# A change to a kernel

A Trainium2 kernel in raw Bass. Each change is traced through the code before it is run; then its result is given, and at the end why.

## The inputs

From the reference program:

~~~python
D_MODEL = 1024
BATCH = 1
SEQ = 256
DEPTH = 2
DEC_BATCH = 8
DEC_SEQ = 4
PAST_LEN = 2048
PAGE_SIZE = 128
N_EVEN = (DEPTH + 1) // 2
N_ODD = DEPTH // 2
CHUNK = 128
EPS = 1e-6
A_HEADS = 4
A_DK = 128
A_DV = 256
A_WIDTH = A_HEADS * A_DV
B_HEADS = 16
B_HEADDIM = 64
B_WIDTH = B_HEADS * B_HEADDIM
B_GROUPS = 2
B_STATE = 128
B_CONV = 4
B_CONV_DIM = B_WIDTH + 2 * B_GROUPS * B_STATE
C_HEADS = 8
C_DK = 128
C_DV = 256
C_WIDTH = C_HEADS * C_DV
ROPE_BASE = 10000.0
D_FF = 2816
FFN_CONV = 3
A_IN = 2 * A_HEADS * A_DK + A_WIDTH + 2 * A_HEADS + A_WIDTH
B_IN = B_WIDTH + B_CONV_DIM + B_HEADS
EVEN_IN = A_IN + B_IN
EVEN_MIX = A_WIDTH + B_WIDTH
ODD_IN = 2 * C_HEADS * C_DK + 2 * C_WIDTH
kernel_name = 'mlstm_ssd_retention_convffn_hybrid_step'
~~~

The reference program's inputs, by name, type and shape:

~~~text
x_prompt: float32 [1, 256, 1024]
x_sample: float32 [8, 4, 1024]
state_mlstm_C: float32 [1, 8, 4, 128, 256]
state_mlstm_n: float32 [1, 8, 4, 128]
state_mlstm_m: float32 [1, 8, 4]
state_ssd_conv: float32 [1, 8, 3, 1536]
state_ssd_h: float32 [1, 8, 16, 64, 128]
state_ret_S: float32 [1, 8, 8, 128, 256]
state_ffn_conv: float32 [2, 8, 2, 5632]
norm_mix_g: float32 [2, 1024]
norm_ffn_g: float32 [2, 1024]
norm_final_g: float32 [1024]
even_w_in: float32 [1, 1024, 5656]
mlstm_igate_b: float32 [1, 4]
mlstm_fgate_b: float32 [1, 4]
mlstm_norm_g: float32 [1, 1024]
ssd_conv_w: float32 [1, 4, 1536]
ssd_conv_b: float32 [1, 1536]
ssd_dt_bias: float32 [1, 16]
ssd_A_log: float32 [1, 16]
ssd_D: float32 [1, 16]
ssd_norm_g: float32 [1, 1024]
even_w_out: float32 [1, 2048, 1024]
odd_w_in: float32 [1, 1024, 6144]
ret_norm_g: float32 [1, 2048]
odd_w_out: float32 [1, 2048, 1024]
ffn_w_up: float32 [2, 1024, 5632]
ffn_conv_w: float32 [2, 3, 5632]
ffn_conv_b: float32 [2, 5632]
ffn_w_down: float32 [2, 2816, 1024]
~~~

## The kernel

This version passes the check below. Parts that the changes do not touch are left out, as marked.

~~~python
import math
from contextlib import ExitStack
import numpy as np
import concourse.bass as bass
from concourse import mybir
F32 = mybir.dt.float32
F32R = mybir.dt.float32r
ALU = mybir.AluOpType
ACT = mybir.ActivationFunctionType
P = 128
D = 1024
KD = D // P
TP, NB, TS = 256, 8, 4
NS = NB * TS
T = TP + NS
EPS = 1e-6
AH, AV = 4, 256
CH, CV = 8, 256
BH, BP, BG = 16, 64, 2
HG = BH // BG
GW = HG * BP
KSCALE = P ** -0.5
FF = 2816
KF = FF // P
XB = 12
W1, W2 = 3, 2
# ... lines 27 to 32 stand in the diff
LOG_GAMMA = [math.log1p(-2.0 ** (-5.0 - h)) for h in range(CH)]
EVEN = [("q", i) for i in range(AH)] + [("k", i) for i in range(AH)] + [("v", i) for i in range(8)] \
    + [("gates", 0)] + [("og", i) for i in range(8)] + [("z", i) for i in range(8)] \
    + [("xbc", i) for i in range(XB)]
ODD = [("rq", i) for i in range(CH)] + [("rk", i) for i in range(CH)] + [("rv", i) for i in range(16)] \
    + [("rg", i) for i in range(16)]
UP = [("up", i) for i in range(2 * KF)]
OUT = [("out", i) for i in range(KD)]
PHASES = [("even", EVEN, KD), ("even_out", OUT, 16), ("up0", UP, KD), ("down0", OUT, KF),
          ("odd", ODD, KD), ("odd_out", OUT, 16), ("up1", UP, KD), ("down1", OUT, KF)]
def plan_tiles():
    tiles, start, at = [], {}, 0
    for phase, kinds, k in PHASES:
        start[phase] = len(tiles)
        for n, (kind, i) in enumerate(kinds):
            first = at + n * k
            if k == 2 * CHUNK:
                first = at + (n // 4) * 4 * k + (n % 4) * CHUNK
# ... lines 51 to 54 left out
TILES, START, CHUNKS = plan_tiles()
BY_DVE = ("gates", "out", "rq", "rk")
def place(t, k):
    K, first = TILES[t][3:]
# ... lines 59 to 63 left out
def parts():
    t = 0
    while t < len(TILES):
        K = TILES[t][3]
# ... lines 68 to 80 left out
JOBS = []
def _jobs():
    def job(name, by):
# ... lines 84 to 90 stand in the diff
            job("abc1", "act")
        front(kind, 0)
        for h in range(n):
            if kind == "a" and h + 2 < n:
                job(f"abc{h + 2}", "act")
            job(f"{kind}o0{h}", "act")
            job(f"{kind}o1{h}", "act")
# ... lines 98 to 109 stand in the diff
    def turned_back(kind, h):
        for i in range(2):
            job(f"{kind}yt{2 * h + i}", "dve")
    job("norm0", "act")
    for i in range(8):
        job(f"v{i}", "dve")
    for name in ("col0", "col1", "adec", "sdec"):
        job(name, "dve")
    heads("a", AH, [f"xn{i}" for i in range(8)])
    for g in range(BG):
        job(f"bn{g}", "act")
    for g in range(BG):
        job(f"cb{g}", "dve")
    job("sbc0", "act")
    job("sbc1", "act")
# ... lines 125 to 131 stand in the diff
            job(f"su0.{h - SU0}", "dve")
    job("si1", "dve")
    job("sp0", "act")
    job("sp1", "act")
    for b in range(NB):
        job(f"su1.{b}", "dve")
    for i in range(8):
        job(f"sy{i}", "dve")
    for g in range(BG):
        job(f"sn{g}", "act")
    job("norm1", "act")
# ... lines 143 to 157 left out
CONST_W = _at
# ... lines 159 to 165 left out
VEC_W = _at
# ... lines 167 to 176 left out
def build(nc, xin, wts, consts, starts, vecs, sconv, fconv, c_in, r_in, h_in,
          y_out, c_out, cp_out, m_out, sconv_out, h_out, hp_out, r_out, rp_out, f_out):
    ctx = ExitStack()
    with ctx:
# ... lines 181 to 193 left out
        xT = keep.take("xT", [P, KD, T])
        hH = keep.take("hH", [P, KD, T], F32R)
        hL = keep.take("hL", [P, KD, T], F32R)
        hF = keep.take("hF", [P, KD, T])
# ... lines 198 to 200 left out
        cst = keep.take("cst", [P, CONST_W])
        vec = keep.take("vec", [P, VEC_W])
# ... lines 203 to 219 left out
        kg = att.take("kg", [P, 2, 2, P])
        kgm = att.take("kgm", [P, NB, P], F32R)
        at_num = att.at
        num = att.take("num", [P, 2, 3, AV + 1])
# ... lines 224 to 227 left out
        kgs = att.take("kgs", [P, P])
        kst = att.take("kst", [P, P], F32R)
        vst = att.take("vst", [P, AV + 2], F32R)
        stats = att.take("stats", [P, 3, 6])
        mv = att.take("mv", [P, 3, 2])
        sm = att.take("sm", [P, 8, 3])
# ... lines 234 to 244 left out
        even = Area(max(ml.at, y2.at))
        xbcT = even.take("xbcT", [P, XB, T])
        zT = even.take("zT", [P, 8, T])
        cols = even.take("cols", [P, 3, 2 * P])
# ... lines 249 to 282 left out
        yn = sd.take("yn", [P, 3, D])
# ... lines 284 to 293 left out
        def const(name):
            at, w = CONSTS[name]
            return cst[:, at:at + w]
# ... lines 297 to 302 left out
        bank = [ctx.enter_context(nc.psum_tensor(f"gemm{i}", [P, 512], F32)) for i in range(4)]
        mixb = [ctx.enter_context(nc.psum_tensor(f"mix{i}", [P, 512], F32)) for i in range(4)]
        def mb(name):
            return mixb[JOB[name] % 4]
        def sem(name):
            return ctx.enter_context(nc.semaphore(name))
        resets_in, kgm_ready, cm_ready = sem("resets_in"), sem("kgm_ready"), sem("cm_ready")
        x_in = [sem(f"x_in{i}") for i in range(2)]
        const_in, table_in, vec_in = sem("const_in"), sem("table_in"), sem("vec_in")
# ... lines 312 to 318 left out
        pst_out, fout_out, small_out, y_stored = (sem(n) for n in ("pst_out", "fout_out", "small_out", "y_stored"))
        act_step, dve_step, pool_step = sem("act_step"), sem("dve_step"), sem("pool_step")
        hi_ready, lo_ready, mid_read = sem("hi_ready"), sem("lo_ready"), sem("mid_read")
        gemm_done, mix_done = sem("gemm_done"), sem("mix_done")
        gemm_act, gemm_dve = sem("gemm_act"), sem("gemm_dve")
        mix_act, mix_dve = sem("mix_act"), sem("mix_dve")
# ... lines 325 to 330 left out
        var_ready, inv_ready, yn_ready = sem("var_ready"), sem("inv_ready"), sem("yn_ready")
        yhi_ready, ylo_ready = sem("yhi_ready"), sem("ylo_ready")
        xws_ready, exp2_ready, e_ready, xw_ready = (sem(n) for n in ("xws_ready", "exp2_ready", "e_ready", "xw_ready"))
        dec_ready, ynat_ready, bm_ready = sem("dec_ready"), sem("ynat_ready"), sem("bm_ready")
        zq_ready, sq2_ready, srs_ready, yg_ready = (sem(n) for n in ("zq_ready", "sq2_ready", "srs_ready", "yg_ready"))
        rope_ready, y_ready = sem("rope_ready"), sem("y_ready")
        ROW = [slice(i * NS, (i + 1) * NS) for i in range(3)]
        STACK = slice(0, 3 * NS)
        kst_hi, klo_ready = sem("kst_hi"), sem("klo_ready")
        vst_hi, vst_ready = sem("vst_hi"), sem("vst_ready")
        xt_ready, xst_hi, bst_hi = sem("xt_ready"), sem("xst_hi"), sem("bst_hi")
        class Steps:
            def __init__(self, eng, own_sem):
                self.eng, self.own, self.count, self.last = eng, own_sem, {}, None
            def do(self, ins, s=None):
                s = self.own if s is None else s
                self.count[s.name] = self.count.get(s.name, 0) + 1
                ins.then_inc(s, 1)
                self.last = (s, self.count[s.name])
            def settle(self):
                self.eng.wait_ge(*self.last)
# ... lines 352 to 355 left out
        def wait_job(eng, name):
            eng.wait_ge(mix_done, JOB[name] + 1)
        def wait_empty(eng, name):
            n = JOB[name]
            eng.wait_ge(mix_act if JOBS[n][1] == "act" else mix_dve, JOB_EMPTIED[n])
# ... lines 361 to 369 left out
            a = ap.unsqueeze(axis)
            return a.broadcast_to([*a.shape[:axis], n, *a.shape[axis + 1:]])
        YA = ((hH, hL), (YH, YL))
# ... lines 373 to 380 stand in the diff
            kind, h, _ = HEADS[hg]
            t = (c_out if out else c_in) if kind == "a" else (r_out if out else r_in)
            w = AV + 1 if kind == "a" else CV
            return t[h][:, 4 * x:4 * x + 4, :], w
        def state(n):
            return (st_a if HEADS[n // 2][0] == "a" else st_r)[n % SLOTS]
# ... lines 387 to 397 stand in the diff
                    c = at[0]
                    if c >= RING:
                        sp.wait_ge(lo_ready, c - RING + 1)
                    sp.dma_start(raw[:, c % RING, :], wts[c]).then_inc(raw_in[c % RING], 16)
                    at[0] += 1
            def load(n):
                if n >= SLOTS:
                    sp.wait_ge(st_out[n % SLOTS], 16 * (n // SLOTS))
                src, w = state_dram(n, False)
                sp.dma_start(state(n)[:, :, 0:w], src).then_inc(st_in[n % SLOTS], 16)
            def heads(kind, count, first, w):
                for h in range(count):
                    hg = first + h
                    wait_empty(sp, f"{kind}sp{h}")
                    sp.dma_start(cp_out[h] if kind == "a" else rp_out[h], pout[:, hg % 2, 0:w]).then_inc(pout_out[hg % 2], 16)
                    for x in range(2):
                        n = 2 * hg + x
                        wait_empty(sp, f"{kind}ss{h}.{4 * x + 3}")
                        dst, _ = state_dram(n, True)
                        sp.dma_start(dst, state(n)[:, :, 0:w]).then_inc(st_out[n % SLOTS], 16)
                    for n in range(2 * hg + SLOTS - 1, 2 * hg + SLOTS + 1):
                        if 2 * first + SLOTS <= n < 2 * (first + count):
                            load(n)
# ... lines 421 to 426 stand in the diff
            stream(16)
            for n in range(3):
                load(n)
            stream(E_OUT + 2 * RING)
            sp.wait_ge(silu_done, XB)
            sp.wait_ge(tail_done, XB)
# ... lines 433 to 435 left out
            sp.wait_ge(ylo_ready, 8)
            for i in range(SLOTS):
                sp.wait_ge(st_out[i], 16 * len(range(i, 2 * AH, SLOTS)))
            for i in range(2):
                sp.wait_ge(pout_out[i], 16 * (AH // 2))
            for n in range(SSLOTS):
                load_ssd(n)
            for n in range(BG * NB):
                g, b = divmod(n, NB)
                if n == NB:
                    for i in range(BG):
                        wait_empty(sp, f"sp{i}")
                        sp.dma_start(hp_out[:, i * GW:(i + 1) * GW], pst[:, i, :]).then_inc(pst_out, 16)
                wait_empty(sp, f"su{g}.{b}")
                sp.dma_start(h_out[b][:, g * GW:(g + 1) * GW], sts[n % SSLOTS]).then_inc(sts_out[n % SSLOTS], 16)
                m = n + SSLOTS - 2
                if SSLOTS <= m < BG * NB:
                    sp.wait_ge(sts_out[m % SSLOTS], 16)
                    load_ssd(m)
                if n == NB - 1:
                    for m in range(n + SSLOTS - 1, BG * NB):
                        sp.wait_ge(sts_out[m % SSLOTS], 16)
                        load_ssd(m)
            stream(R_IN + 16)
            for n in range(2 * AH, 2 * AH + SLOTS):
                load(n)
# ... lines 462 to 470 stand in the diff
            def tiles(ts, rhs, operand=None, k0=0, k1=None):
                K = TILES[ts[0]][3]
                k1 = K if k1 is None else k1
                for t in ts:
                    if t >= 4 and k0 == 0:
                        wait_tile_empty(pe, t - 4)
                for k in range(k0, k1):
                    if operand is not None:
                        pe.wait_ge(operand[0], operand[1] + k + 1)
                    for t in ts:
# ... lines 481 to 489 left out
                        last = mm(out, lo, xh, start=False, stop=(k == K - 1))
                        if k == K - 1:
                            last.then_inc(gemm_done, 1)
                        elif pos == CHUNK - 1:
                            last.then_inc(mid_read, 1)
# ... lines 495 to 502 left out
            def free_bank(name):
                n = JOB[name]
                assert n == turn_of[0], name
                turn_of[0] += 1
                if n >= 4:
                    wait_empty(pe, JOBS[n - 4][0])
                return mb(name)
            def norm(n):
                out = free_bank(f"norm{n}")[:, 0:T]
                for i in range(KD):
                    pe.wait_ge(sq_ready, KD * n + i + 1)
                    last = mm(out, ones, hF[:, i, :], start=(i == 0), stop=(i == KD - 1))
                last.then_inc(mix_done, 1)
            def normed(k):
                return hH[:, k, :], hL[:, k, :]
            def turn(name, src):
                out = free_bank(name)
                for g, (a, n) in enumerate(((0, P), (P, P), (TP, NS))):
                    last = nc.tensor.transpose(out[0:n, g * P:(g + 1) * P], src[:, a:a + n], ident)
                last.then_inc(mix_done, 1)
            def turn_back(name, src):
                out = free_bank(name)
                for g, (a, n) in enumerate(((0, P), (P, P), (TP, NS))):
                    last = nc.tensor.transpose(out[:, a:a + n], src(g)[0:n], ident[0:n, 0:n])
                last.then_inc(mix_done, 1)
# ... lines 528 to 531 left out
            def log_rows(name, rows, n, h):
                out = free_bank(name)
                one = ident[0:n, h:h + 1].broadcast_to([n, P])
                mm(out[:, 0:BLK], identR[:], drop[:], start=True, stop=False)
                mm(out[:, 0:TP], one, rows[0:n, 0:TP], start=False, stop=False)
                mm(out[:, TP:BLK], one, rows[0:n, P:T], start=False, stop=True).then_inc(mix_done, 1)
            def row_max(h):
                log_rows(f"abc{h}", nM, AH, h)
            def front(kind, h, qk):
                q, k = qk(h)
                if kind == "r":
                    pe.wait_ge(rope_ready, CH + h + 1)
                out = free_bank(f"{kind}sc{h}")
                scores(out, k, q).then_inc(mix_done, 1)
# ... lines 546 to 558 stand in the diff
                    ahead()
                out = free_bank(f"{kind}oi{h}")
                pe.wait_ge(qm_ready, hg + 1)
                for b in range(NB):
                    n = 2 * hg + b // 4
                    pe.wait_ge(st_in[n % SLOTS], 16 * (n // SLOTS + 1))
                    last = mm(out[0:NS, 0:w], qTm[:, hg % 2, b, :], state(n)[:, b % 4, 0:w],
                              start=(b == 0), stop=(b == NB - 1))
# ... lines 567 to 580 stand in the diff
                    turn_back(f"{kind}yt{2 * h + i}", lambda g: num[:, hg % 2, g, i * P:(i + 1) * P])
            def heads(kind, n, first, qk, va, w):
                for h in range(n):
                    if kind == "a" and h + 2 < n:
                        row_max(h + 2)
                    middle(kind, h, first + h, lambda g: va(g, h), w, (lambda: front(kind, h + 1, qk)) if h + 1 < n else None)
            def ffn(l):
                norm(2 * l + 1)
                t0 = START[f"up{l}"]
                tiles([t0, t0 + 1], normed, (xlo_ready, KD * (2 * l + 1)))
# ... lines 591 to 597 left out
            def gate_columns():
# ... lines 599 to 602 left out
                for h in range(AH):
                    last = mm(out[:, h * NB:(h + 1) * NB], ident[0:AH, h:h + 1].broadcast_to([AH, P]),
                              rsm[0:AH, 2, 0:NB], start=True, stop=True)
                last.then_inc(mix_done, 1)
                out = free_bank("sdec")
                mm(out[:, 0:NB * BH], ones[0:BH, :], dg[0:BH, :, :].rearrange("p b h -> p (b h)"),
                   start=True, stop=True).then_inc(mix_done, 1)
            pe.wait_ge(const_in, 16)
# ... lines 611 to 631 left out
            for g in range(BG):
                out = free_bank(f"cb{g}")
                scores(out, xbcT[:, 8 + g, :], xbcT[:, 10 + g, :]).then_inc(mix_done, 1)
            def say(h):
# ... lines 636 to 642 left out
                mm(out[0:NS, 2 * BP:3 * BP], e[0:NS, TP + P:BLK], x[0:NS, 2, :], start=True, stop=True)\
                    .then_inc(mix_done, 1)
# ... lines 645 to 648 left out
            def si(g):
                out = free_bank(f"si{g}")
                pe.wait_ge(cm_ready, 1)
                for b in range(NB):
                    n = g * NB + b
                    pe.wait_ge(sts_in[n % SSLOTS], 16 * (n // SSLOTS + 1))
                    last = mm(out[0:NS, :], cm[:, g, b, :], sts[n % SSLOTS], start=(b == 0), stop=(b == NB - 1))
                last.then_inc(mix_done, 1)
            def sp_(g):
                sl = slice(g * GW, (g + 1) * GW)
                out = free_bank(f"sp{g}")
                mm(out[:, :], bnat[:, 0, g, :], xdt[:, 0, sl], start=True, stop=False)
                mm(out[:, :], bnat[:, 1, g, :], xdt[:, 1, sl], start=False, stop=True).then_inc(mix_done, 1)
            def su(g, b):
                sl = slice(g * GW, (g + 1) * GW)
                out = free_bank(f"su{g}.{b}")
                mm(out[:, :], bm[STACK, b, g, :], xws[STACK, sl], start=True, stop=True).then_inc(mix_done, 1)
# ... lines 666 to 687 left out
            for g in range(BG):
                out = free_bank(f"sn{g}")
                for i in range(4):
                    pe.wait_ge(sq2_ready, 4 * g + i + 1)
                    last = mm(out[:, 0:T], ones, xbcT[:, 4 * g + i, :], start=(i == 0), stop=(i == 3))
                last.then_inc(mix_done, 1)
# ... lines 694 to 714 left out
        def _(eng):
# ... lines 716 to 718 left out
            def split(upto):
                while at[0] <= min(upto, CHUNKS - 1):
                    c = at[0]
                    eng.wait_ge(raw_in[c % RING], 16 * (c // RING + 1))
                    if c >= RING:
                        wait_read(eng, c - RING)
                    s.do(act(wh[:, c % RING, :], raw[:, c % RING, :], ACT.Copy), hi_ready)
                    at[0] += 1
# ... lines 727 to 730 left out
            eps = vec[:, VEC_W - 1:VEC_W]
            def log_and_exp():
                nc.scalar.preload_act_table_set("natural_log_exp_and_others")
            def norm(n):
                log_and_exp()
                if n:
                    eng.wait_ge(xlo_ready, KD * n)
# ... lines 738 to 742 left out
                for i in range(KD):
                    if n:
                        eng.wait_ge(x_ready, KD * (n - 1) + i + 1)
                    elif i % (KD // 2) == 0:
# ... lines 747 to 753 stand in the diff
                s.settle()
                s.do(act(rstd[:], rstd[:], ACT.Exp, scale=-0.5), rstd_ready)
                if n == 4:
                    return
                for i in range(KD):
                    eng.wait_ge(h_ready, KD * n + i + 1)
                    s.do(act(hH[:, i, :], hF[:, i, :], ACT.Copy), xhi_ready)
            def y_high(n, dst, src):
                s.do(act(dst, src, ACT.Copy), yhi_ready)
            def weights(kind, h, hg):
                sl = hg % 2
                if h >= 2:
                    wait_empty(eng, f"{kind}sc{h - 2}")
                if kind == "a":
                    wait_job(eng, f"abc{h}")
                    b = mb(f"abc{h}")
                    s.do(act(E[:, sl, 0:TP], b[:, 0:TP], ACT.Exp, bias=cols[:, 0, h:h + 1]))
                    s.do(act(E[:, sl, TP:TP + P], b[:, TP:TP + P], ACT.Exp, bias=cols[:, 1, h:h + 1]))
                    s.do(act(E[0:NS, sl, TP + P:BLK], b[0:NS, TP + P:BLK], ACT.Exp, bias=cols[0:NS, 2, h:h + 1]), mix_act)
                else:
                    s.do(act(E[:, sl, :], dist, ACT.Exp, scale=LOG_GAMMA[h]), exp_ready)
            def back(kind, h, Y):
                for i in range(2):
# ... lines 777 to 798 stand in the diff
                        wait_job(eng, f"{kind}o{g}{h}")
                        s.do(act(num[:, hg % 2, g, 0:w], mb(f"{kind}o{g}{h}")[:, 0:w], ACT.Copy), mix_act)
                    if hg >= 2:
# ... lines 802 to 808 stand in the diff
                    if hg == 0:
                        silu_x(XB - 2)
# ... lines 811 to 822 stand in the diff
                t0 = START[f"up{l}"]
                eng.wait_ge(zeroed, 4 + 2 * l)
                def silu(j):
# ... lines 826 to 829 left out
                def high(j):
                    eng.wait_ge(hid_ready, KF * l + j + 1)
                    s.do(act(HH[:, j, :], hidF[:, j % 3, :], ACT.Copy), hidhi_ready)
# ... lines 833 to 862 left out
            for t in range(T0, START["even_out"]):
# ... lines 864 to 892 left out
                elif kind == "og":
                    if i == 0:
                        eng.wait_ge(xlo_ready, KD)
# ... lines 896 to 898 left out
                elif kind == "xbc":
# ... lines 900 to 903 left out
                    s.do(act(p[:, W1:W1 + TP], b[:, 0:TP], ACT.Copy))
                    s.do(act(padded(p, W1)[:, :, W1:], smp(b), ACT.Copy), gemm_act)
                    if i >= 2:
                        silu_x(i - 2)
                if t == FRONT - 1:
                    log_and_exp()
# ... lines 910 to 915 stand in the diff
            for g in range(BG):
                wait_job(eng, f"bn{g}")
                b = mb(f"bn{g}")
                s.do(act(bnat[:, 0:2, g, :], b[:, 0:TP].rearrange("p (g n) -> p g n", g=2), ACT.Copy))
                s.do(act(bst[ROW[0], g, :], b[0:NS, TP:TP + P], ACT.Copy), bst_hi)
                s.do(act(bst[ROW[2], g, :], b[0:NS, TP:TP + P], ACT.Copy), bst_hi)
                s.do(act(bnat[0:NS, 2, g, :], b[0:NS, TP:TP + P], ACT.Copy), mix_act)
# ... lines 923 to 928 stand in the diff
                    wait_job(eng, f"say{h - 3}")
                b, x = mb(f"sbc{h}"), E2[:, h % 3, :]
                c = P + h
# ... lines 932 to 937 stand in the diff
            log_and_exp()
            for i in range(8):
                eng.wait_ge(zq_ready, i + 1)
                s.do(act(xbcT[:, i, :], zT[:, i, :], ACT.Square), sq2_ready)
            for g in range(BG):
                wait_job(eng, f"sn{g}")
                s.do(act(rst2[:, g, :], mb(f"sn{g}")[:, 0:T], ACT.Ln, scale=1.0 / GW, bias=eps), mix_act)
                s.settle()
                s.do(act(rst2[:, g, :], rst2[:, g, :], ACT.Exp, scale=-0.5), srs_ready)
# ... lines 947 to 954 left out
            for j in range(len(ODD)):
# ... lines 956 to 964 left out
                elif kind == "rg":
                    wait_tile(eng, t)
                    if i == 8:
                        eng.wait_ge(xlo_ready, 3 * KD)
# ... lines 969 to 976 left out
        def _(eng):
            s = Steps(eng, dve_step)
            do, settle = s.do, s.settle
            ts, tt, stt = nc.vector.tensor_scalar, nc.vector.tensor_tensor, nc.vector.scalar_tensor_tensor
            copy = nc.vector.tensor_copy
            at = [0]
            def split(upto):
                while at[0] <= min(upto, CHUNKS - 1):
                    c = at[0]
                    eng.wait_ge(hi_ready, c + 1)
                    if c >= RING:
                        wait_read(eng, c - RING)
                    do(tt(wl[:, c % RING, :], raw[:, c % RING, :], wh[:, c % RING, :].bitcast(F32), ALU.subtract), lo_ready)
                    at[0] += 1
# ... lines 991 to 997 stand in the diff
                        do(stt(out=hF[:, i, :], in0=xT[:, i, :], scalar=v(f"norm{n}", i), in1=rstd[:],
                               op0=ALU.mult, op1=ALU.mult), h_ready if n < 4 else y_ready)
                    if i and n < 4:
                        eng.wait_ge(xhi_ready, KD * n + i)
                        do(tt(hL[:, i - 1, :], hF[:, i - 1, :], hH[:, i - 1, :].bitcast(F32), ALU.subtract), xlo_ready)
            def out_tiles(phase, n):
                for i in range(KD):
                    t = START[phase] + i
                    split(last_chunk(t) + 3)
# ... lines 1007 to 1015 left out
            def column(s_, i, g):
                n = NS if g == 2 else P
                return cols[0:n, g, P * s_ + i:P * s_ + i + 1]
            def front(kind, h, hg):
                sl = hg % 2
                if kind == "a":
                    wait_empty(eng, f"abc{h}")
                else:
                    eng.wait_ge(exp_ready, h + 1)
                wait_job(eng, f"{kind}sc{h}")
                b = mb(f"{kind}sc{h}")
                do(stt(out=Sp[:, sl, 0:TP + P], in0=b[:, 0:TP + P], scalar=KSCALE, in1=E[:, sl, 0:TP + P],
# ... lines 1028 to 1064 stand in the diff
                for g in range(3):
                    do(nc.vector.bn_stats(out=stats[0:NS if g == 2 else P, g, :], in_=num[0:NS if g == 2 else P, sl, g, 0:CV]))
                if kind == "a":
                    den = num[:, sl, :, AV]
                    do(stt(out=sm[:, 0, :], in0=den, scalar=-1.0, in1=den, op0=ALU.mult, op1=ALU.max))
                settle()
                for g in range(3):
                    do(nc.vector.bn_aggr(out=mv[0:NS if g == 2 else P, g, :], in_=stats[0:NS if g == 2 else P, g, :]))
                if kind == "a":
                    do(tt(sm[:, 1, :], sm[:, 0, :], cols[:, :, 64 + h], ALU.max))
                    settle()
                    do(nc.vector.reciprocal(sm[:, 2, :], sm[:, 1, :]))
                    settle()
# ... lines 1078 to 1089 stand in the diff
                    n = NS if g == 2 else P
                    do(ts(num[0:n, sl, g, 0:CV], num[0:n, sl, g, 0:CV], mv[0:n, g, 0:1], sm[0:n, 7, g:g + 1],
                          ALU.subtract, ALU.mult), yn_ready if g == 2 else None)
            def back(kind, h):
                for i in range(2):
                    n = 2 * h + i
                    wait_job(eng, f"{kind}yt{n}")
                    if n >= 2:
                        eng.wait_ge(ylo_ready, (16 if kind == "r" else 0) + n - 1)
                    if kind == "a":
                        gate, gain = hF[:, n, :], v("ag", n)
                    else:
                        gate, gain = (gT[:, n, :] if n < 8 else hF[:, n - 8, :]), v("rg", n)
                    do(stt(out=yF[:, n % 2, :], in0=mb(f"{kind}yt{n}")[:, 0:T], scalar=gain, in1=gate,
# ... lines 1104 to 1117 stand in the diff
                do(ts(y, x[:, 0:width], taps[0], bias, ALU.mult, ALU.add))
                for j in range(1, len(taps)):
                    settle()
                    do(stt(out=y, in0=x[:, j:j + width], scalar=taps[j], in1=y, op0=ALU.mult, op1=ALU.add),
                       conv_done if j == len(taps) - 1 else None)
            def ffn(l):
                norm(2 * l + 1)
                t0 = START[f"up{l}"]
                for j in range(KF + 2):
# ... lines 1127 to 1137 left out
                    if 1 <= j <= KF:
                        p, sl = j - 1, (j - 1) % 2
# ... lines 1140 to 1152 left out
            def gate_rows(t):
# ... lines 1154 to 1185 left out
                first = smp(li)[:, :, 0]
# ... lines 1187 to 1277 left out
            def su(g, b_):
                x = sts[(g * NB + b_) % SSLOTS]
                if g and b_ % 2:
                    x3 = x.rearrange("p (h e) -> p h e", h=HG)
                    do(tt(x3, x3, bc(sdec[:, b_, g * HG:(g + 1) * HG], 2, BP), ALU.mult))
                wait_job(eng, f"su{g}.{b_}")
                if g and b_ % 2:
                    settle()
                else:
                    eng.wait_ge(dec_ready, NB + b_ // 2 + 1 if g else b_ + 1)
                do(tt(x, mb(f"su{g}.{b_}")[:, :], x, ALU.add), mix_dve)
            for h in range(BH + 1):
                if h < BH:
                    wait_empty(eng, f"sbc{h}")
                    x, c = E2[:, h % 3, :], cbm[:, h // HG, :]
                    for part in ((slice(0, P), slice(0, TP + P)), (slice(0, NS), slice(TP + P, BLK))):
# ... lines 1294 to 1310 stand in the diff
            si(1)
            add_si(1)
            for b_ in range(NB):
                su(1, b_)
            for i in range(8):
                wait_job(eng, f"sy{i}")
                do(stt(out=ty[:, i % 2, :], in0=xbcT[:, i, :], scalar=v("D", i), in1=mb(f"sy{i}")[:, 0:T],
                       op0=ALU.mult, op1=ALU.add), mix_dve)
# ... lines 1319 to 1327 left out
            out_tiles("even_out", 0)
# ... lines 1329 to 1355 left out
        def _(eng):
# ... lines 1357 to 1378 left out
            def queries(kind, h, hg, q):
                if hg >= 2:
                    kk, hh, _ = HEADS[hg - 2]
                    wait_job(eng, f"{kk}oi{hh}")
# ... lines 1383 to 1385 left out
            def back(kind, h, Y):
                for i in range(2):
                    n = 2 * h + i
                    eng.wait_ge(yhi_ready, (16 if kind == "r" else 0) + n + 1)
                    hi, lo = Y[n // 8]
                    do(tt(lo[:, n % 8, :], yF[:, n % 2, :], hi[:, n % 8, :].bitcast(F32), ALU.subtract), ylo_ready)
            def heads(kind, count, first, q, Y, w, values):
                queries(kind, 0, first, q(0))
                for h in range(count):
                    hg = first + h
                    eng.wait_ge(kst_hi, 2 * hg + 2)
                    settle()
                    do(tt(kst[ROW[1]], kgs[0:NS], kst[ROW[0]].bitcast(F32), ALU.subtract), klo_ready)
                    settle()
                    if h:
                        wait_job(eng, f"{kind}ss{h - 1}.{NB - 1}")
                    do(tt(kgm[STACK], bc(kst[STACK].bitcast(F32), 1, NB), bc(mine[STACK], 2, P), ALU.mult), kgm_ready)
                    eng.wait_ge(vst_hi, 2 * hg + 2)
                    settle()
                    do(tt(vst[ROW[2], 0:w], values(h), vst[ROW[0], 0:w].bitcast(F32), ALU.subtract), vst_ready)
                    settle()
                    if h + 1 < count:
# ... lines 1408 to 1463 left out
            for j in range(2 * CH):
                i = j % CH
                wait_tile_empty(eng, START["odd"] + j)
# ... lines 1467 to 1470 left out
            for i in range(SLOTS):
                eng.wait_ge(st_out[i], 16 * len(range(i, 2 * (AH + CH), SLOTS)))
            for i in range(2):
                eng.wait_ge(pout_out[i], 16 * ((AH + CH) // 2))
# ... lines 1475 to 1480 left out
def constants():
# ... lines 1482 to 1504 left out
    rk = np.zeros((P, 3, CH))
# ... lines 1506 to 1511 left out
def starts():
    first = np.zeros(T)
    first[0] = 1
# ... lines 1515 to 1518 left out
def kernel(**inputs):
# ... lines 1520 to 1528 left out
    xin = np.ascontiguousarray(np.swapaxes(tiled(tokens), 1, 2))
# ... lines 1530 to 1545 left out
    vecs = np.zeros((P, VEC_W), np.float32)
# ... lines 1547 to 1585 left out
    y = untiled(np.swapaxes(r["y_out"], 1, 2))
# ... lines 1587 to 1589 left out
    sc = untiled(np.swapaxes(r["sconv_out"], 1, 2))
# ... lines 1591 to 1599 left out
~~~

## The check

Each version is built for the chip and then run in the instruction-level simulator with its race detector on. The run must end, and the outputs must be finite and agree with the reference within bounds. A version can fail by a data race, a semaphore race, a deadlock, NaN or inf, wrong values, a read of memory that it has not written, or a refusal by the build. The simulator fills memory that was never written with NaN and refuses most reads of bytes that still belong to an earlier tile.

## Change 1, to the kernel above

~~~diff
--- before.py
+++ after.py
@@ -27,6 +27,7 @@
 CHUNK = 8
 RING = 4
 SI0, SU0 = 6, BH - NB
+TOGETHER = {"a": 1, "r": 2}
 SLOTS = 5
 SSLOTS = 11
 BLK = 2 * P + P + NS
@@ -84,7 +85,7 @@
         JOBS.append((name, by))
     def front(kind, h):
         job(f"{kind}sc{h}", "dve")
-        job(f"{kind}kn{h}", "dve")
+        job(f"{kind}kn{h}", "act")
     def heads(kind, n, tail=()):
         if kind == "a":
             job("abc0", "act")
@@ -98,12 +99,12 @@
             job(f"{kind}sp{h}", "act")
             if h + 1 < n:
                 front(kind, h + 1)
-            job(f"{kind}oi{h}", "dve")
+            job(f"{kind}oi{h}", "act")
             job(f"{kind}os{h}", "dve")
+            for b in range(TOGETHER[kind] - 1, NB, TOGETHER[kind]):
+                job(f"{kind}ss{h}.{b}", "dve")
             if h:
                 turned_back(kind, h - 1)
-            for b in range(NB):
-                job(f"{kind}ss{h}.{b}", "dve")
         for name in tail:
             job(name, "dve")
         turned_back(kind, n - 1)
@@ -125,7 +126,7 @@
     for h in range(BH):
         if h + 2 < BH:
             job(f"sbc{h + 2}", "act")
-        job(f"say{h}", "dve")
+        job(f"say{h}", "act" if h >= SU0 else "dve")
         if h == SI0:
             job("si0", "dve")
         if h >= SU0:
@@ -373,8 +374,8 @@
         YR = ((hH, hL), (RH, RL))
         T0 = START["even"]
         XBC0 = T0 + 33
-        COLS = T0 + 29
-        FRONT = START["even_out"] - 2
+        COLS = T0 + 27
+        FRONT = T0 + 30
         HEADS = [("a", h, h) for h in range(AH)] + [("r", h, AH + h) for h in range(CH)]
         def state_dram(n, out):
             hg, x = divmod(n, 2)
@@ -387,11 +388,6 @@
         block = ctx.enter_context(nc.Block())
         @block.sync
         def _(sp):
-            for i in range(2):
-                half = slice(i * KD // 2, (i + 1) * KD // 2)
-                sp.dma_start(xT[:, half, :], xin[:, half, :]).then_inc(x_in[i], 16)
-            sp.dma_start(vec[:], vecs).then_inc(vec_in, 16)
-            sp.dma_start(cst[:, 0:2 * P], consts[:, 0:2 * P]).then_inc(const_in, 16)
             at = [0]
             def stream(end):
                 while at[0] < end:
@@ -421,6 +417,13 @@
             def load_ssd(n):
                 g, b = divmod(n, NB)
                 sp.dma_start(sts[n % SSLOTS], h_in[b][:, g * GW:(g + 1) * GW]).then_inc(sts_in[n % SSLOTS], 16)
+            for i in range(2):
+                half = slice(i * KD // 2, (i + 1) * KD // 2)
+                sp.dma_start(xT[:, half, :], xin[:, half, :]).then_inc(x_in[i], 16)
+                if i == 0:
+                    sp.dma_start(cst[:, 0:2 * P], consts[:, 0:2 * P]).then_inc(const_in, 16)
+            stream(2)
+            sp.dma_start(vec[:], vecs).then_inc(vec_in, 16)
             stream(RING)
             sp.dma_start(cst[:, 2 * P:], consts[:, 2 * P:]).then_inc(table_in, 16)
             sp.dma_start(resets[0:BH], starts).then_inc(resets_in, 16)
@@ -462,9 +465,10 @@
             stream(R_OUT + 2 * RING)
             heads("r", CH, AH, CV)
             stream(CHUNKS)
-            sp.wait_ge(y_ready, KD)
-            sp.dma_start(y_out, hF[:]).then_inc(y_stored, 16)
-            sp.wait_ge(y_stored, 16)
+            for i in range(0, KD, 2):
+                sp.wait_ge(y_ready, i + 2)
+                sp.dma_start(y_out[:, i:i + 2, :], hF[:, i:i + 2, :]).then_inc(y_stored, 16)
+            sp.wait_ge(y_stored, 16 * KD // 2)
         @block.tensor
         def _(pe):
             mm = nc.tensor.matmul
@@ -546,13 +550,14 @@
                 turn(f"{kind}kn{h}", k)
             def middle(kind, h, hg, va, w, ahead):
                 s = Sp[:, hg % 2, :]
-                wait_empty(pe, f"{kind}kn{h}")
+                wait_empty(pe, f"{kind}sc{h}")
                 out = free_bank(f"{kind}o0{h}")
                 mm(out[:, 0:w], s[:, 0:P], va(0), start=True, stop=True).then_inc(mix_done, 1)
                 out = free_bank(f"{kind}o1{h}")
                 mm(out[:, 0:w], s[:, P:TP], va(0), start=True, stop=False)
                 mm(out[:, 0:w], s[:, TP:TP + P], va(1), start=False, stop=True).then_inc(mix_done, 1)
                 out = free_bank(f"{kind}sp{h}")
+                wait_empty(pe, f"{kind}kn{h}")
                 mm(out[:, 0:w], kg[:, hg % 2, 0, :], va(0), start=True, stop=False)
                 mm(out[:, 0:w], kg[:, hg % 2, 1, :], va(1), start=False, stop=True).then_inc(mix_done, 1)
                 if ahead is not None:
@@ -567,14 +572,17 @@
                 last.then_inc(mix_done, 1)
                 out = free_bank(f"{kind}os{h}")
                 mm(out[0:NS, 0:w], s[0:NS, TP + P:BLK], va(2)[0:NS], start=True, stop=True).then_inc(mix_done, 1)
+                pe.wait_ge(kgm_ready, hg + 1)
+                pe.wait_ge(vst_ready, hg + 1)
+                even, m = w + w % 2, TOGETHER[kind]
+                for b in range(m - 1, NB, m):
+                    out = free_bank(f"{kind}ss{h}.{b}")
+                    for i in range(m):
+                        last = mm(out[:, i * even:(i + 1) * even], kgm[STACK, b - m + 1 + i, :], vst[STACK, 0:even],
+                                  start=True, stop=True)
+                    last.then_inc(mix_done, 1)
                 if h:
                     back(kind, h - 1, hg - 1)
-                pe.wait_ge(kgm_ready, hg + 1)
-                pe.wait_ge(vst_ready, hg + 1)
-                for b in range(NB):
-                    out = free_bank(f"{kind}ss{h}.{b}")
-                    even = w + w % 2
-                    mm(out[:, 0:even], kgm[STACK, b, :], vst[STACK, 0:even], start=True, stop=True).then_inc(mix_done, 1)
             def back(kind, h, hg):
                 pe.wait_ge(yn_ready, hg + 1)
                 for i in range(2):
@@ -747,7 +755,7 @@
                         eng.wait_ge(x_in[i // (KD // 2)], 16)
                     s.do(act(hF[:, i, :], xT[:, i, :], ACT.Square), sq_ready)
                 if n == 0:
-                    split(0)
+                    split(1)
                     eng.wait_ge(vec_in, 16)
                 wait_job(eng, f"norm{n}")
                 s.do(act(rstd[:], mb(f"norm{n}")[:, 0:T], ACT.Ln, scale=1.0 / D, bias=eps), mix_act)
@@ -777,22 +785,36 @@
                     n = 2 * h + i
                     wait_empty(eng, f"{kind}yt{n}")
                     y_high(n, Y[n // 8][0][:, n % 8, :], yF[:, n % 2, :])
+            def keys(kind, h, hg):
+                wait_job(eng, f"{kind}kn{h}")
+                b = mb(f"{kind}kn{h}")
+                def wk(g, n):
+                    if kind == "a":
+                        return cols[0:n, g, 96 + h:97 + h]
+                    return const("retk")[0:n, g * CH + h:g * CH + h + 1]
+                for g in range(2):
+                    s.do(act(kg[:, hg % 2, g, :], b[:, g * P:(g + 1) * P], ACT.Copy, scale=wk(g, P)))
+                if hg:
+                    eng.wait_ge(kgm_ready, hg)
+                for dst in (kst[ROW[0]], kst[ROW[2]], kgs[0:NS]):
+                    s.do(act(dst, b[0:NS, TP:TP + P], ACT.Copy, scale=wk(2, NS)), mix_act if dst.dtype == F32 else kst_hi)
+            def inverse(hg):
+                eng.wait_ge(var_ready, hg + 1)
+                s.do(act(sm[:, 5, :], sm[:, 4, :], ACT.Ln, bias=eps))
+                s.settle()
+                s.do(act(sm[:, 6, :], sm[:, 5, :], ACT.Exp, scale=-0.5), inv_ready)
             def heads(kind, count, first, Y, w, values):
                 if kind == "r":
                     log_and_exp()
                     eng.wait_ge(rope_ready, 2 * CH)
                     weights(kind, 0, first)
                     weights(kind, 1, first + 1)
+                    keys(kind, 0, first)
                 eng.wait_ge(zeroed, 3 if kind == "a" else 5)
                 if kind == "a":
                     s.do(act(vst[STACK, AV + 1:AV + 2], ones[STACK, 0:1], ACT.Copy, scale=0.0))
                 for h in range(count):
                     hg = first + h
-                    wait_empty(eng, f"{kind}kn{h}")
-                    if hg:
-                        eng.wait_ge(kgm_ready, hg)
-                    s.do(act(kst[ROW[0]], kgs[0:NS], ACT.Copy), kst_hi)
-                    s.do(act(kst[ROW[2]], kgs[0:NS], ACT.Copy), kst_hi)
                     if h + 2 < count:
                         weights(kind, h + 2, hg + 2)
                     for g in range(2):
@@ -802,7 +824,10 @@
                         eng.wait_ge(pout_out[hg % 2], 16 * (hg // 2))
                     wait_job(eng, f"{kind}sp{h}")
                     s.do(act(pout[:, hg % 2, 0:w], mb(f"{kind}sp{h}")[:, 0:w], ACT.Copy), mix_act)
+                    if h + 1 < count:
+                        keys(kind, h + 1, hg + 1)
                     if h:
+                        inverse(hg - 1)
                         wait_job(eng, f"{kind}ss{h - 1}.{NB - 1}")
                     for row in ROW[0:2]:
                         s.do(act(vst[row, 0:w], values(h), ACT.Copy), vst_hi)
@@ -811,12 +836,12 @@
                         silu_x(XB - 1)
                         log_and_exp()
                         split(E_OUT + RING - 1)
+                    wait_job(eng, f"{kind}oi{h}")
+                    wq = cols[0:NS, 2, 32 + h:33 + h] if kind == "a" else const("retq")[0:NS, h:h + 1]
+                    s.do(act(num[0:NS, hg % 2, 2, 0:w], mb(f"{kind}oi{h}")[0:NS, 0:w], ACT.Copy, scale=wq), mix_act)
                     if h:
                         back(kind, h - 1, Y)
-                    eng.wait_ge(var_ready, hg + 1)
-                    s.do(act(sm[:, 5, :], sm[:, 4, :], ACT.Ln, bias=eps))
-                    s.settle()
-                    s.do(act(sm[:, 6, :], sm[:, 5, :], ACT.Exp, scale=-0.5), inv_ready)
+                inverse(first + count - 1)
                 back(kind, count - 1, Y)
             def ffn(l):
                 norm(2 * l + 1)
@@ -910,6 +935,7 @@
                     wait_empty(eng, "sdec")
                     weights("a", 0, 0)
                     weights("a", 1, 1)
+                    keys("a", 0, 0)
             heads("a", AH, 0, YA, AV + 1, lambda h: vA[0:NS, 2, h, :])
             for i in (3, 4):
                 eng.wait_ge(st_out[i], 16)
@@ -923,6 +949,11 @@
             eng.wait_ge(xt_ready, 1)
             for row in ROW[0:2]:
                 s.do(act(xws[row, :], yn[0:NS, 0, :], ACT.Copy), xst_hi)
+            def empty_say(h):
+                wait_job(eng, f"say{h}")
+                b, sl = mb(f"say{h}"), slice(h * BP, (h + 1) * BP)
+                s.do(act(yn[:, 0:2, sl], b[:, 0:2 * BP].rearrange("p (g n) -> p g n", g=2), ACT.Copy))
+                s.do(act(yn[0:NS, 2, sl], b[0:NS, 2 * BP:3 * BP], ACT.Copy), mix_act)
             for h in range(BH):
                 wait_job(eng, f"sbc{h}")
                 if h >= 3:
@@ -932,6 +963,9 @@
                 s.do(act(x[:, 0:TP], b[:, 0:TP], ACT.Exp, bias=cols[:, 0, c:c + 1]))
                 s.do(act(x[:, TP:TP + P], b[:, TP:TP + P], ACT.Exp, bias=cols[:, 1, c:c + 1]))
                 s.do(act(x[0:NS, TP + P:BLK], b[0:NS, TP + P:BLK], ACT.Exp, bias=cols[0:NS, 2, c:c + 1]), mix_act)
+                if h - 1 >= SU0:
+                    empty_say(h - 1)
+            empty_say(BH - 1)
             for g in range(BG):
                 wait_job(eng, f"sp{g}")
                 s.do(act(pst[:, g, :], mb(f"sp{g}")[:, :], ACT.Copy), mix_act)
@@ -991,7 +1025,7 @@
             def norm(n):
                 if n == 0:
                     eng.wait_ge(vec_in, 16)
-                    split(0)
+                    split(1)
                 eng.wait_ge(rstd_ready, n + 1)
                 for i in range(KD + 1):
                     if i < KD:
@@ -1028,37 +1062,21 @@
                        op0=ALU.mult, op1=ALU.mult))
                 do(stt(out=Sp[0:NS, sl, TP + P:BLK], in0=b[0:NS, TP + P:BLK], scalar=KSCALE,
                        in1=E[0:NS, sl, TP + P:BLK], op0=ALU.mult, op1=ALU.mult), mix_dve)
-                wait_job(eng, f"{kind}kn{h}")
-                b = mb(f"{kind}kn{h}")
-                if kind == "a":
-                    wk = [column(0, 96 + h, g) for g in range(3)]
-                else:
-                    rk = const("retk")
-                    wk = [rk[0:NS if g == 2 else P, g * CH + h:g * CH + h + 1] for g in range(3)]
-                for g in range(2):
-                    do(ts(kg[:, sl, g, :], b[:, g * P:(g + 1) * P], wk[g], None, ALU.mult))
-                if hg:
-                    eng.wait_ge(klo_ready, hg)
-                do(ts(kgs[0:NS], b[0:NS, TP:TP + P], wk[2], None, ALU.mult), mix_dve)
             def middle(kind, h, hg, w):
                 sl = hg % 2
-                wait_job(eng, f"{kind}oi{h}")
-                wq = column(0, 32 + h, 2) if kind == "a" else const("retq")[0:NS, h:h + 1]
                 y = num[0:NS, sl, 2, 0:w]
-                do(ts(y, mb(f"{kind}oi{h}")[0:NS, 0:w], wq, None, ALU.mult), mix_dve)
+                wait_empty(eng, f"{kind}oi{h}")
                 wait_job(eng, f"{kind}os{h}")
-                settle()
                 do(tt(y, mb(f"{kind}os{h}")[0:NS, 0:w], y, ALU.add), mix_dve)
-                if h:
-                    back(kind, h - 1)
-                for b_ in range(NB):
+                m = TOGETHER[kind]
+                for b_ in range(m - 1, NB, m):
                     n = 2 * hg + b_ // 4
                     wait_job(eng, f"{kind}ss{h}.{b_}")
                     dec = adec[:, h, b_:b_ + 1] if kind == "a" else math.exp(LOG_GAMMA[h] * TS)
-                    x = state(n)[:, b_ % 4, 0:w]
-                    do(stt(out=x, in0=x, scalar=dec, in1=mb(f"{kind}ss{h}.{b_}")[:, 0:w],
+                    x = state(n)[:, b_ % 4 - m + 1:b_ % 4 + 1, 0:w]
+                    do(stt(out=x, in0=x, scalar=dec, in1=mb(f"{kind}ss{h}.{b_}")[:, 0:m * w].rearrange("p (m w) -> p m w", m=m),
                            op0=ALU.mult, op1=ALU.add), mix_dve)
-            def head_norm(kind, h, hg):
+            def statistics(kind, h, hg):
                 sl = hg % 2
                 settle()
                 wait_empty(eng, f"{kind}o1{h}")
@@ -1078,12 +1096,15 @@
                     do(tt(sm[:, 3, :], mv[:, :, 1], sm[:, 2, :], ALU.mult))
                     settle()
                     do(tt(sm[:, 4, :], sm[:, 3, :], sm[:, 2, :], ALU.mult), var_ready)
-                    eng.wait_ge(inv_ready, hg + 1)
-                    do(tt(sm[:, 7, :], sm[:, 6, :], sm[:, 2, :], ALU.mult))
                 else:
                     settle()
                     do(copy(sm[:, 4, :], mv[:, :, 1]), var_ready)
-                    eng.wait_ge(inv_ready, hg + 1)
+            def normalise(kind, h, hg):
+                sl = hg % 2
+                eng.wait_ge(inv_ready, hg + 1)
+                if kind == "a":
+                    do(tt(sm[:, 7, :], sm[:, 6, :], sm[:, 2, :], ALU.mult))
+                else:
                     do(copy(sm[:, 7, :], sm[:, 6, :]))
                 settle()
                 for g in range(3):
@@ -1104,14 +1125,22 @@
                            op0=ALU.mult, op1=ALU.mult), mix_dve)
             def heads(kind, count, first, w):
                 for h in range(count):
+                    hg = first + h
+                    if h:
+                        statistics(kind, h - 1, hg - 1)
                     if h + 1 < count:
-                        front(kind, h + 1, first + h + 1)
-                    if first + h == 0:
+                        front(kind, h + 1, hg + 1)
+                    if h:
+                        normalise(kind, h - 1, hg - 1)
+                    if hg == 0:
                         convolve_x(XB - 1)
-                    middle(kind, h, first + h, w)
-                    if first + h == 0:
+                    middle(kind, h, hg, w)
+                    if hg == 0:
                         split(E_OUT + RING - 1)
-                    head_norm(kind, h, first + h)
+                    if h:
+                        back(kind, h - 1)
+                statistics(kind, count - 1, first + count - 1)
+                normalise(kind, count - 1, first + count - 1)
             def convolve(n, x, width, taps, bias):
                 eng.wait_ge(fill_done, n + 1)
                 y = cy[:, n % 4, 0:width]
@@ -1294,17 +1323,20 @@
                         do(tt(x[part], x[part], c[part], ALU.mult),
                            e_ready if part[0].stop == NS else None)
                 if h:
-                    wait_job(eng, f"say{h - 1}")
-                    b = mb(f"say{h - 1}")
-                    sl = slice((h - 1) * BP, h * BP)
+                    m = h - 1
+                if h and m >= SU0:
+                    wait_empty(eng, f"say{m}")
+                    su(0, m - SU0)
+                elif h:
+                    wait_job(eng, f"say{m}")
+                    b = mb(f"say{m}")
+                    sl = slice(m * BP, h * BP)
                     do(copy(yn[:, 0:2, sl], b[:, 0:2 * BP].rearrange("p (g n) -> p g n", g=2)))
                     do(copy(yn[0:NS, 2, sl], b[0:NS, 2 * BP:3 * BP]), mix_dve)
                     if h - 1 == SI0:
                         si(0)
                     if h == HG:
                         add_si(0)
-                    if h - 1 >= SU0:
-                        su(0, h - 1 - SU0)
             for g in range(2):
                 x = xdt[:, g, :].rearrange("p (h e) -> p h e", h=BH)
                 do(tt(x, x, bc(cols[:, g, P + 96:P + 96 + BH], 2, BP), ALU.mult), xw_ready if g else None)
~~~

### Trace

1. The hunks, in order.
- `TOGETHER`: one batch per `ss` job for "a", two for "r".
- Jobs: `kn`, `oi` and `say8..15` are now emptied by "act"; `ss` jobs come before `yt`; "r" keeps only `ss.1,3,5,7`.
- `COLS` 29→27, `FRONT` 43→30, relative to `T0`.
- SP: first loads reordered, `stream(2)` before `vec`; `y_out` stored in four DMAs on `y_stored`.
- PE `middle`: waits `sc` empty first and `kn` empty before `sp`; `ss` matmuls before `back`, `m` per bank.
- ACT and DVE `norm`: `split(1)`.
- ACT: new `keys` (writes `kg`, `kst`, `kgs`; `kst_hi`, `mix_act`, `kgm_ready`), `inverse` moved, `oi` copied into `num`, new `empty_say` into `yn`.
- DVE: loses the `kn` and `oi` copies and the `klo_ready` wait; `head_norm` is split and delayed one head; `su(0, ·)` waits `say` empty.
- The Pool block is unchanged.

2. Job order in the head loop. List for head h: `abc{h+2}`, `o0`, `o1`, `sp`, `sc{h+1}`, `kn{h+1}`, `oi`, `os`, `ss…`, `yt`. PE calls `free_bank` in this order, so the assert holds. ACT raises `mix_act` for `abc{h+2}`, `o0`, `o1`, `sp`, `kn{h+1}`, `oi`; DVE raises `mix_dve` for `sc{h+1}`, `os`, `ss…`, `yt`. Both agree with the list.

3. Who writes `kgs`, and what releases its reader? `keys` runs `for dst in (kst[ROW[0]], kst[ROW[2]], kgs[0:NS])` with `mix_act if dst.dtype == F32 else kst_hi`. `kst` is F32R and `kgs` is F32. For hg = 0: write of `kst[0:32]`, `kst_hi` = 1; write of `kst[64:96]`, `kst_hi` = 2; write of `kgs[0:32]`, which raises only `mix_act`. Pool does `eng.wait_ge(kst_hi, 2 * hg + 2)`, `settle()`, then `tt(kst[ROW[1]], kgs[0:NS], kst[ROW[0]]…)`. The wait is met at 2, by the instruction before the `kgs` write, and `settle()` covers only Pool's own last instruction. In the passing code DVE wrote `kgs`, ACT did `wait_empty(kn)` and then raised `kst_hi`, so the write lay before the signal. Can an earlier Pool wait cover it? The printed one in `queries` is `wait_job(oi{hh})` for head hg−2, issued on PE before `kn` of head hg; the `ss{h-1}` wait comes after the read; the `vst_hi` wait of the previous trip does cover it for every head but the first of each `heads` call, since ACT runs `keys(h+1)` before the `vst` copies. The rest of `queries` (lines 1383 to 1385) is left out. For hg = 5 the wait is 12 and for hg = 11 it is 24, each again reached one instruction early. By `kst_hi` and these waits alone, the ACT write of `kgs` and the Pool read are unordered on the first head of each `heads` call, first at `keys("a", 0, 0)`.

4. The dropped `klo_ready` wait. `keys(hg)` waits `kgm_ready >= hg`; Pool raises it after the `klo_ready` subtract and a `settle()`, and after its own read of `kst[STACK]`. The overwrite of `kgs` and `kst` is therefore safe in that direction. `kg[:, hg % 2]` was last read by `sp` of head hg−2, and ACT has passed `wait_job(sp{h})` of head hg−1 first.

5. A cycle in the head loop? `keys(h+1)` needs `kgm_ready = hg+1`: Pool needs `kst_hi` from `keys(h)` and `ss{h-1}.7`, which rests on `vst_hi` of the previous trip. `inverse(hg-1)` needs `var_ready = hg`, raised by `statistics(h-1)` at the top of DVE's trip h. `normalise(h-1)` needs `inverse`, behind `kn{h+1}`, whose bank held `o0{h}`, emptied by ACT earlier in the trip. ACT `back(h-1)` waits on `yt`, behind `ss{h}`, which needs the `vst` copies made before it. Each chain ends in earlier work.

6. `num` and `sm`. ACT writes `num[:, hg % 2]` after `wait_job(o0{h})`; `yt` of head h−2 was issued in trip h−1, and matmuls complete in program order (the Trainium skill, "TensorE: Matmul & The Clock Gate"). DVE reads `y` after `wait_empty(oi{h})`. `sm[:, 4]` is rewritten only after `normalise` passed `inv_ready` of the head before.

7. Paired `ss` for "r": `even` = 256, outputs at columns 0:256 and 256:512, one bank. Each matmul has `start=True, stop=True`; the second clears bits, not data (the Trainium skill, "PSUM — Partial Sum Buffer"), and nothing accumulates. b = 1 uses `kgm` 0, 1 and `state[:, 0:2]`; b = 7 uses 6, 7 and `state[:, 2:4]` of n = 2hg+1. `dec` is one constant. SP's `ss{h}.3` and `.7` exist. For "a", 258 columns are written and 257 read.

8. SSD job order, `SU0` = 8. The list puts `sbc{h+2}` before `say{h}`, so the "act" jobs run `sbc9, sbc10, say8, sbc11, say9, …, sbc15, say13, say14, say15`. ACT does `if h - 1 >= SU0: empty_say(h - 1)` after `sbc{h}`, giving `sbc9, say8, sbc10, say9, …, sbc15, say14, say15`. With `sbc9` at count c, ACT reaches c+1 with `say8`, the list position of `sbc10`. The definition of `JOB_EMPTIED` is left out. If it counts in list order, DVE's `wait_empty(sbc10)` passes before ACT writes `E2[:, 1]`: a second race. `si(0)` (h = 7) and `add_si(0)` (h = 8, m = 7) still fall in the `elif` branch.

9. New operands. `keys` and the `oi` copy read PSUM on ACT with a `[P,1]` SBUF scale, a form the Trainium skill, "ScalarE: Activation LUTs", lists. For a scale on partitions 0:32 with output on 64:96, the Trainium skill does not say. `cols` is ready after `wait_empty(sdec)`, which follows `col0` and `col1` on `mix_dve`. No buffer is added.

10. SP and the start. `split(1)` needs chunks 0 and 1, issued by `stream(2)` with no wait. The stores wait `y_ready` 2, 4, 6, 8; the one wait on `y_stored` is 16·8//2 = 64, all four DMAs. The PE uses of `COLS` and `FRONT` are left out; `akn0` needs only `sdec` empty, which ACT also waits for just before.

11. Weighing. The printed lines give no refusal and no cycle. The `kgs` access of step 3 is not ordered by `kst_hi` on any schedule, so a race there is likely. Should Pool read first, it could show as an unwritten read, but the missing order is the fault. The `mix_act` mismatch of step 8 is of the same kind. The forecast is a data race on `kgs` between ACT and Pool.

Verdict before the run: it fails with a data race (chance of passing: 3 in 100).

### Result

The version failed with a data race.

~~~text
PsumBankConflict: PSUM bank conflict (core 0): PE WRITE(mix0) and the earlier Activation READ(mix0) both use PSUM bank 4, partitions 0-31, and nothing orders them: the earlier instruction is Activation instruction #279 and engine PE is only synchronized with Activation instructions through #276.
Prior Instruction I-9474 : ACT Activation out=[dt.float32@E2_125_set+800:[[1248, 32], [1, 32]]] in=[dt.float32@mix0_set+384:[[512, 32], [1, 32]], dt.float32@cols_96_set+650:[[768, 32], [1, 1]], 1, 0] func=ActivationFunctionType.Exp  update:S[mix_act]++1
Current Instruction I-2544 :  PE Matmult wait:S[e_ready]>=10 out=[dt.float32@mix0_set:[[512, 128], [1, 64]]] in=[dt.float32@xdt_113_set+576:[[3072, 128], [1, 64]], dt.float32@E2_125_set:[[1248, 128], [1, 128]]] start_tensor_calc=True stop_tensor_calc=True tile_size=(128, 128) tile_position=(0, 0) 
~~~

## Trying a fix

Step 8: Activation #279 is the third exponential of `sbc10` (650 = 512 + 138); the matmul waiting `e_ready` 10 is `say9`, four jobs later in `mix0`. PE's knowledge ends at #276, `say8`'s last copy. ACT must follow list order. Step 3's early `kst_hi` signal for `kgs` needs a wait too.

~~~diff
--- before.py
+++ after.py
@@ -964,6 +964,7 @@
                 s.do(act(x[:, TP:TP + P], b[:, TP:TP + P], ACT.Exp, bias=cols[:, 1, c:c + 1]))
                 s.do(act(x[0:NS, TP + P:BLK], b[0:NS, TP + P:BLK], ACT.Exp, bias=cols[0:NS, 2, c:c + 1]), mix_act)
-                if h - 1 >= SU0:
-                    empty_say(h - 1)
+                if h - 2 >= SU0:
+                    empty_say(h - 2)
+            empty_say(BH - 2)
             empty_say(BH - 1)
             for g in range(BG):
@@ -1427,4 +1428,5 @@
                     hg = first + h
                     eng.wait_ge(kst_hi, 2 * hg + 2)
+                    wait_empty(eng, f"{kind}kn{h}")
                     settle()
                     do(tt(kst[ROW[1]], kgs[0:NS], kst[ROW[0]].bitcast(F32), ALU.subtract), klo_ready)
~~~

ACT now empties `sbc9, sbc10, say8, sbc11, say9` through `say13, say14, say15`, as listed, so each `mix_act` count names its job. `sbc{h+2}` needs only `su0` work from earlier DVE trips, so no cycle appears. Pool's added wait is met by the `kgs` copy directly after `kst_hi`. The left-out `yn` readers and the rest of the layer remain the risk, a modest one. Chance of passing: 83 in 100.

The patched version passed the check.

The run confirms that the list-order `mix_act` counts cure the `mix0` conflict; the patched version was not run on a chip. No run tested either hunk alone, so the need for Pool's `kn` wait is not proven. ACT gives up emptying `say8` before `sbc10`. The forecast's "needs only `su0` work" is false: `sbc10` and `sbc11` reuse the banks of `say6` and `say7`, and ACT also waits for `say{h - 3}`.

## Why change 1 failed

`wait_empty` compares one counter with `JOB_EMPTIED[n]`, so an engine must empty its jobs in list order; the rule comes from the code. Before the change DVE emptied every `say`, so `mix_act` counted only the `sbc` jobs in this loop. On a chip, overlapping accesses would be harmful: the Trainium skill, "PSUM — Partial Sum Buffer", gives a collision error and wrong data for two engines on one bank and quadrant.

The trace in hindsight. The forecast rested on the `kgs` race of step 3, not on the reported fault. Step 8 found the real mismatch, both orders correct, but followed it only to DVE and `E2[:, 1]`, missing PE's `free_bank("say9")`. It rested on the left-out `JOB_EMPTIED`; the message bears out counting in list order. Step 8 is false in calling DVE's access to `E2[:, 1]` a second race: in the trip before, DVE waits for `say8` to be empty, count c+2 in list order, and ACT reaches c+2 only with the last Exp of `sbc10`. Step 11 is false in "The forecast is a data race on `kgs`": the run stopped on `mix0` in the SSD loop, after the "a" heads, without reporting `kgs`. For the "a" heads after the first, Pool's printed `vst_hi` wait of the previous trip orders the pair; for head 0 why is not shown, and step 3 rested partly on left-out Pool lines. The patched version adds a wait there, so its pass does not settle whether the check would have reported `kgs`.

To carry over. When a job is moved to another emptying engine and waits count one shared semaphore by list position, write out the list order and that engine's increment order side by side. On a mismatch, test every waiter, the PSUM bank reuse four jobs later included.
